# A change to a kernel

A Trainium2 kernel in raw Bass. Each change is traced through the code before it is run; then its result is given, and at the end why.

## The inputs

From the reference program:

~~~python
D_MODEL = 1024
BATCH = 1
SEQ = 512
DEPTH = 2
CHUNK = 64
Q_BLOCK = 128
EPS = 1e-6
ROPE_THETA = 10000.0
CONV_DIM = D_MODEL
CONV_W = 3
SSD_HEADS = 16
SSD_HEAD_DIM = 64
SSD_DIM = SSD_HEADS * SSD_HEAD_DIM
SSD_GROUPS = 2
SSD_STATE = 64
SSD_CONV_W = 4
SSD_CONV_DIM = SSD_DIM + 2 * SSD_GROUPS * SSD_STATE
IN_EVEN = 3 * CONV_DIM + SSD_DIM + SSD_CONV_DIM + SSD_HEADS
MIX_EVEN = CONV_DIM + SSD_DIM
DIFF_HEADS = 8
DIFF_HEAD_DIM = 64
D_FF = 2816
N_EXPERTS = 8
TOP_K = 2
MOE_BLOCK = 128
N_EVEN = (DEPTH + 1) // 2
N_ODD = DEPTH // 2
kernel_name = "hybrid_conv_ssd_diffattn_moe_trunk"
~~~

The reference program's inputs, by name, type and shape:

~~~text
x: float32 [1, 512, 1024]
even_norm_mix: float32 [1, 1024]
even_w_in: float32 [1, 1024, 5392]
even_conv_w: float32 [1, 3, 1024]
ssd_conv_w: float32 [1, 4, 1280]
ssd_conv_b: float32 [1, 1280]
ssd_dt_bias: float32 [1, 16]
ssd_a_log: float32 [1, 16]
ssd_d: float32 [1, 16]
ssd_norm_g: float32 [1, 1024]
even_w_out: float32 [1, 2048, 1024]
even_norm_ffn: float32 [1, 1024]
ffn_w_gate: float32 [1, 1024, 2816]
ffn_w_up: float32 [1, 1024, 2816]
ffn_w_down: float32 [1, 2816, 1024]
odd_norm_mix: float32 [1, 1024]
attn_w_qkv: float32 [1, 1024, 3072]
attn_q_norm: float32 [1, 64]
attn_k_norm: float32 [1, 64]
attn_lambda_q1: float32 [1, 64]
attn_lambda_k1: float32 [1, 64]
attn_lambda_q2: float32 [1, 64]
attn_lambda_k2: float32 [1, 64]
attn_sub_norm: float32 [1, 128]
attn_w_o: float32 [1, 1024, 1024]
odd_norm_ffn: float32 [1, 1024]
moe_w_router: float32 [1, 1024, 8]
moe_w_gate: float32 [1, 8, 1024, 2816]
moe_w_up: float32 [1, 8, 1024, 2816]
moe_w_down: float32 [1, 8, 2816, 1024]
~~~

## The kernel

This version passes the check below. Parts that the changes do not touch are left out, as marked.

~~~python
import math
import numpy as np
import concourse.bass as bass
from concourse import mybir
F32 = mybir.dt.float32
F32R = mybir.dt.float32r
BF16 = mybir.dt.bfloat16
I32 = mybir.dt.int32
U32 = mybir.dt.uint32
ALU = mybir.AluOpType
ACT = mybir.ActivationFunctionType
AX = mybir.AxisListType
P = 128
# ... lines 14 to 37 left out
GROUP = 32
# ... lines 39 to 41 left out
WIDE = E - SMALL
# ... lines 43 to 48 left out
S_CHUNKS = 6
S_RAW = 8
# ... lines 51 to 75 left out
def build_trunk(nc, t, h_slots):
# ... lines 77 to 118 left out
    w_dt = cbm[:].rearrange("p a (b c) -> p (a b) c", c=GROUP)
# ... lines 120 to 154 left out
    ps = nc.alloc_psum_tensor("ps", [P, 8, 512], F32)
# ... lines 156 to 160 left out
    def sem(name):
        sems[name] = nc.alloc_semaphore(name)
        return sems[name]
    unit_in = [sem(f"unit_in{i}") for i in range(RAW_SLOTS)]
    hi_done, lo_done, unit_used = sem("hi_done"), sem("lo_done"), sem("unit_used")
    landed = [sem(f"landed{i}") for i in range(S_RAW)]
    x_in, feat_in = landed[0:NT], landed[NT:S_RAW]
# ... lines 168 to 221 left out
    for half in range(2):
# ... lines 223 to 233 left out
    for s, at in enumerate((scratch, scratch + 24576, NT * D * 4 + 24576, NT * D * 4)):
# ... lines 235 to 237 left out
        w_slots.append((wg, wu, wd))
    assert o <= NT * D * 4 + 24576
    gate_in, up_in, down_in = ([sem(f"{name}_in{s}") for s in range(WSLOTS)] for name in ("wg", "wu", "wd"))
    w_router, o = place("w_router", [P, KD, GROUP], F32, scratch + 57344)
# ... lines 242 to 330 left out
    def _(pe):
# ... lines 332 to 342 left out
        def token_out(g, u0, depth, source, between=None, tiles=range(NT)):
# ... lines 344 to 576 left out
        for k in range(KD):
            g = slice(GROUP * (k % 4), GROUP * (k % 4) + GROUP)
# ... lines 579 to 677 left out
        for half in range(2):
# ... lines 679 to 790 left out
        def route(tt):
            pe.wait_ge(hT_made, 2 * tt + (2 if tt < NT - 1 else 1))
            for k in range(KD):
                if tt == NT - 1 and k == 4:
                    pe.wait_ge(hT_last, 1)
                g = slice(GROUP * (k % 4), GROUP * (k % 4) + GROUP)
# ... lines 797 to 829 left out
    def _(act):
# ... lines 831 to 849 left out
        def turned_high(n, hi, u0, scale=1.0, last_two=None):
# ... lines 851 to 900 left out
        def silu_xbc(f):
            act.wait_ge(xbc_conv, f + 1)
            act.activation(xbcT[:, f, :], xbc_acc[:, f % 2, :], ACT.Silu).then_inc(xbc_silu, 1)
# ... lines 904 to 906 left out
        for g in range(2):
# ... lines 908 to 911 left out
            for tt in range(NT):
                act.activation(zs[:, tt, 512 * g:512 * g + 512], ps[:, 4 * g + tt, :], ACT.Silu,
# ... lines 914 to 962 left out
        for half in range(2):
            u0 = U_FF + half * FF_HALF
            for f in range(HALF_FT):
# ... lines 966 to 969 left out
                act.activation(ff_gate[:, n % 2, :], ps[:, HID_BANK[half] + 2 * (n % 2), :], ACT.Silu).then_inc(ff_silu, 1)
# ... lines 971 to 1170 left out
        for half in range(2):
# ... lines 1172 to 1335 left out
        half = slice(64, P)
# ... lines 1337 to 1455 left out
        for half in range(2):
# ... lines 1457 to 1645 left out
def build_experts(nc, out, h_slots, acc_evac, soft_end, x_sb, sem, place, ps, gain, gain_in, ident, ones, t_incl, stat,
# ... lines 1647 to 1662 left out
    y_rows, o = place("y_rows_sb", [P, D], F32, o)
    y_rows2, o = place("y_rows2_sb", [P, D], F32, o)
    assert o <= 8 * NT * D * 4
    first_info, o2 = place("first_info", [P, 2, INFO], F32, soft_end)
    pass_info, o2 = place("pass_info", [P, 4, 2], F32, o2)
    rest_info, o2 = place("rest_info", [P, 4, 2], F32, o2)
    out_rows = out[0]
    last_rows, _ = place("last_rows", [P, D], F32, scratch + 65536 - D * 4)
    last_sums, _ = place("last_sums", [P, D], F32, 5 * NT * D * 4 + 2 * D * 4)
    place_no, o3 = place("place_no", [P, CAP], F32, scratch + 49152)
    pick, _ = place("pick", [P, NT, CAP], F32, o3)
    w_home = (scratch, scratch + 24576, NT * D * 4 + 24576, NT * D * 4)
    s_home = [w_home[i // 3] + 8192 * (i % 3) for i in range(6)] + [0, 8192]
    s_raw = [place(f"s_raw{i}", [P, 2, 1024], F32, s_home[i])[0] for i in range(S_RAW)]
    s_hi = [place(f"s_hi{i}", [P, 1024], F32R, w_home[2 + i // 3] + 8192 * (i % 3))[0] for i in range(S_HL)]
    s_lo = [place(f"s_lo{i}", [P, 1024], F32R, w_home[2 + i // 3] + 8192 * (i % 3) + 4096)[0] for i in range(S_HL)]
    s_silu, o_s = place("s_silu", [P, 2, 512], F32, 4 * NT * D * 4)
    s_hid, o_s = place("s_hid", [P, 2, 512], F32, o_s)
    xT_rest, o_s = place("xT_rest", [P, KD, CAP2], F32, o_s)
    assert o_s <= 4 * NT * D * 4 + 2 * KD * CAP * 4
    s_hid_hi, o_s = place("s_hid_hi", [P, 2, 512], F32R, o_hid)
    s_hid_lo, o_s = place("s_hid_lo", [P, 2, 512], F32R, o_s)
    s_x1_hi, o_s = place("s_x1_hi", [P, KD, P], F32R, o_s)
    rest_silu, o_s = place("rest_silu", [P, 2, P], F32, o_s)
    rest_hid, o_s = place("rest_hid", [P, P], F32, o_s)
    rest_hidT, o_s = place("rest_hidT", [P, 2, P], F32, o_s)
    assert o_s <= o_hid + (FT + 2) * CAP * 4
    s_x1_lo, _ = place("s_x1_lo", [P, KD, P], F32R, scratch + 65536 - D * 4)
    s_x0_hi, o_s = place("s_x0_hi", [P, KD, P], F32R, 8 * NT * D * 4)
    s_x0_lo, _ = place("s_x0_lo", [P, KD, P], F32R, o_s)
    s_x_hi, s_x_lo = (s_x0_hi, s_x1_hi), (s_x0_lo, s_x1_lo)
    def cut(lo, n):
        return rt[:, lo:lo + n]
    table_spare, logits, tops = cut(8, 4), cut(16, 32), cut(48, 32)
    chosen, onehot = cut(80, 8), cut(96, 64)
    sel, rank, cnt = cut(160, 32), cut(192, 32), cut(224, 8)
    more, end, first_more = cut(232, 8), cut(240, 8), cut(248, 8)
    slot_f, gate, iota_e, iota_w, ones8 = cut(256, 8), cut(264, 8), cut(272, 8), cut(280, 16), cut(296, 8)
    key, sorted_key = cut(304, 8), cut(312, 8)
    work, gdiff = cut(320, 64), cut(384, 12)
    pass_e, pos = cut(400, 8), cut(416, 8)
    width_e, base_e, delta_e, over = cut(424, 8), cut(432, 8), cut(440, 8), cut(600, 32)
    steps, first_e, back_no = cut(448, 128), cut(88, 8), cut(632, 8)
    swap, keep, top_g, mine = cut(576, 4), cut(580, 4), cut(584, 8), cut(592, 4)
    slot_i, extra_i = idx[:, 0:8], idx[:, 16:17]
    token_f, part_no, extra_no, lower = cut(396, 4), cut(596, 1), cut(597, 1), cut(598, 1)
    gate_diff, gate_exp, sel_made, ranked = sem("gate_diff"), sem("gate_exp"), sem("sel_made"), sem("ranked")
    routing, scattered = sem("routing"), sem("scattered")
    ORDER_MADE, EXTRAS_MADE, SLOTS_MADE = 1, 2, 3
    rows_got, pool_step = sem("rows_got"), sem("pool_step")
    x_turned, x_copied, xT_made = sem("x_turned"), sem("x_copied"), sem("xT_made")
    tile_done, silu_done, hid_made = sem("tile_done"), sem("silu_done"), sem("hid_made")
    down_done, acc_read = sem("down_done"), sem("acc_read")
    y_turned, y_copied = sem("y_turned"), sem("y_copied")
    first_in, info_got = sem("first_in"), sem("info_got")
    out_begun, sums_got, sums_made, sums_stored = sem("out_begun"), sem("sums_got"), sem("sums_made"), sem("sums_stored")
    places_ready, picks_made, picked = sem("places_ready"), sem("picks_made"), sem("picked")
    xT_started = sem("xT_started")
# ... lines 1721 to 1727 stand in the diff
    def infos_through(w):
        return 2 * min(w, RESTS) + max(0, w - RESTS)
    def sums_through(w):
        return 2 * min(w, RESTS) + max(0, min(w, E - 1) - RESTS)
    def small_x_turned(t):
        return 2 * WIDE + 1 + t + min(t, 1)
    def main_uses(s):
        return (WIDE * ROUNDS - s + WSLOTS - 1) // WSLOTS
    def extra_uses(s):
        return (ROUNDS - s + WSLOTS - 1) // WSLOTS
    def chunk_units(r):
        return 4 if r < S_CHUNKS - 1 else FT % 4
    def gate_unit(t, r):
        return t * S_UNITS + sum(2 * chunk_units(q) + (chunk_units(q - 1) if q else 0) for q in range(r))
    def up_unit(t, r):
# ... lines 1743 to 1751 stand in the diff
        return 6 if t == 0 else 6 + r % 2
    def same_banks(t, r):
        return (t == 0 and r > 0) or (t == 1 and r <= 2)
    def wait_low(eng, u):
        eng.wait_ge(s_low, u + 1)
    def low_part(eng, u):
        eng.wait_ge(s_high, u + 1)
        return eng.tensor_tensor(s_lo[u % S_HL][:], s_raw[u // 2 % S_RAW][:, u % 2, :], s_hi[u % S_HL][:].bitcast(F32),
                                 ALU.subtract)
    def n_extra(eng):
        return eng.value_load(extra_i[0:1, :], min_val=0, max_val=EXTRA)
    @block.sync
    def _(sp):
        def load_rows(w):
            sp.dma_start(x_rows[:], h_slots[bass.ds(w * CAP, P), :]).then_inc(rows_got, 16)
            sp.dma_start(x_rows2[0:CAP2, :], h_slots[bass.ds(w * CAP + P, CAP2), :]).then_inc(rows_got, 16)
        def load_small_rows(w):
            sp.dma_start(x_rows[:], h_slots[w * CAP:w * CAP + P, :]).then_inc(rows_got, 16)
        def load_small(t):
            w = WIDE + t
            e = sp.value_load(pass_t[0:1, 0, w:w + 1], min_val=0, max_val=E - 1)
            w_gate, w_up, w_down = t_moe
            def load(u, src, n):
                q = u // 2
                if q in (0, 3):
                    sp.wait_ge(down_done, WIDE * ROUNDS - 3 + q // 3)
# ... lines 1778 to 1784 stand in the diff
                             src.rearrange("(k p) n -> p k n", p=P)).then_inc(s_in[q % S_RAW], 16)
            for r in range(S_CHUNKS):
                c = slice(512 * r, min(512 * r + 512, FT * P))
                for u0, weight in ((gate_unit(t, r), w_gate), (up_unit(t, r), w_up)):
                    if r < S_CHUNKS - 1:
                        load(u0, weight[e, 0:D // 2, c], 512)
                        load(u0 + 2, weight[e, D // 2:D, c], 512)
                    else:
                        load(u0, weight[e, :, c], 256)
                for q in ((r - 1,) if 1 <= r < S_CHUNKS - 1 else (r - 1, r) if r else ()):
                    for i in range(0, chunk_units(q), 2):
                        b = 4 * q + i
                        load(down_unit(t, q) + i, w_down[e, b * P:(b + 2) * P, :], D)
                if r == 0 and t + 1 < SMALL:
                    sp.wait_ge(x_turned, small_x_turned(t))
                    sp.wait_ge(info_got, infos_through(w + 1))
                    load_small_rows(w + 1)
        sp.wait_ge(routing, ORDER_MADE)
        for w in range(WIDE):
            e = sp.value_load(pass_t[0:1, 0, w:w + 1], min_val=0, max_val=E - 1)
            for r in range(ROUNDS):
                u = w * ROUNDS + r
                if u >= WSLOTS:
                    sp.wait_ge(down_done, u - WSLOTS + 1)
                load_expert_hidden(sp, e, r, u % WSLOTS)
                if r:
                    load_expert_down(sp, e, r - 1, (u - 1) % WSLOTS)
                if r == ROUNDS - 1:
                    load_expert_down(sp, e, r, u % WSLOTS)
                if r == (WSLOTS if w else WSLOTS + 2):
                    if w == 0:
                        sp.wait_ge(scattered, 16 * 2 * NT)
                        sp.dma_start(first_info[:, 0, :], h_slots[0:P, D:ROW]).then_inc(first_in, 16)
                        sp.dma_start(first_info[0:CAP2, 1, :], h_slots[P:CAP, D:ROW]).then_inc(first_in, 16)
                    else:
                        sp.wait_ge(info_got, infos_through(w + 1))
                    sp.wait_ge(x_turned, w * 2 + 2)
                    load_rows(w + 1)
                if w == 1 and r < NT:
                    if r == 0:
                        sp.wait_ge(acc_evac, 48)
                    sp.dma_start(out_rows[r * P:(r + 1) * P, :], x_sb[:, r, :]).then_inc(out_begun, 16)
        for t in range(SMALL):
            load_small(t)
        sp.wait_ge(routing, EXTRAS_MADE)
        n = n_extra(sp)
        with sp.Fori(0, EXTRA) as x:
            with sp.If(x < n):
                e = sp.value_load(pass_t[0:1, 0, bass.ds(x + E, 1)], min_val=0, max_val=E - 1)
                sp.wait_ge(x_turned, x * 2 + (2 * RESTS + SMALL - 1))
                sp.wait_ge(info_got, x * 2 + infos_through(E))
                load_rows(x + E)
                sp.wait_ge(s_used, SMALL * S_UNITS)
                for r in range(ROUNDS):
                    sp.wait_ge(down_done, x * ROUNDS + (WIDE * ROUNDS + max(0, r - WSLOTS + 1)))
                    load_expert_hidden(sp, e, r, r % WSLOTS)
                    load_expert_down(sp, e, r, r % WSLOTS)
        sp.wait_ge(sums_stored, n * 32 + rows_through(E))
        sp.sem_inc(pool_step, 1)
    @block.tensor
    def _(pe):
# ... lines 1846 to 1858 left out
        for bank in range(3):
# ... lines 1860 to 1868 left out
        def turn_x_main():
            for k in range(KD):
                mm = pe.transpose(ps[:, 6 + k // 4, (k % 4) * P:(k % 4 + 1) * P], x_rows[:, k * P:(k + 1) * P],
                                  ident[:])
            mm.then_inc(x_turned, 1)
        def turn_x_rest(bank=6):
# ... lines 1875 to 1878 left out
        def turn_y(lo, n, bank=6):
# ... lines 1880 to 1882 left out
        def hidden_tile(f, bank, s, width, first=False):
# ... lines 1884 to 1898 left out
        def main_pass(w, width):
            def hidden(f):
                u, g = w * ROUNDS + f // 2, w * FT + f
                s = u % WSLOTS
                if f % 2 == 0:
                    pe.wait_ge(gate_in[s], 16 * (u // WSLOTS + 1))
                    pe.wait_ge(up_in[s], 16 * (u // WSLOTS + 1))
                if g >= 3:
                    pe.wait_ge(hid_made, g - 2)
                hidden_tile(f, 3 + g % 3, s, width, g == 0)
            def down_round(r):
                u = w * ROUNDS + r
                pe.wait_ge(hid_made, w * FT + 2 * r + 2)
                pe.wait_ge(down_in[u % WSLOTS], 16 * (u // WSLOTS + 1))
                down(r, u % WSLOTS, width)
            if w:
                pe.wait_ge(xT_made, w + 1)
            else:
                pe.wait_ge(xT_started, 2)
            for r in range(ROUNDS):
                if r == 8:
                    if w + 1 < WIDE:
                        pe.wait_ge(x_copied, w * 2 + 3)
                    else:
                        pe.wait_ge(s_x_low, 2)
                hidden(2 * r)
                hidden(2 * r + 1)
                if r == 1 and w >= 1:
                    pe.wait_ge(acc_read, w)
                    pe.wait_ge(x_copied, w * 2 + 2)
                    turn_y(0, P)
                if r == 2 and w >= 1:
                    pe.wait_ge(y_copied, w * 2 - 1)
                    turn_y(P, CAP2)
                if r == 6:
                    if w >= 1:
                        pe.wait_ge(y_copied, w * 2)
                    pe.wait_ge(rows_got, 32 * (w + 1))
                    turn_x_main()
                if r == 8:
                    turn_x_rest()
                if r >= 1:
                    down_round(r - 1)
            down_round(ROUNDS - 1)
        def small_pass(t):
            xh, xl = s_x_hi[t % 2], s_x_lo[t % 2]
            def products(out, sh, sl, u, cut, first, last):
                wh, wl = s_hi[u % S_HL][:, cut], s_lo[u % S_HL][:, cut]
                pe.matmul(out, sh, wh, start=first, stop=False, skip_group_check=True)
                pe.matmul(out, sh, wl, start=False, stop=False, skip_group_check=True)
                return pe.matmul(out, sl, wh, start=False, stop=last, skip_group_check=True)
            def rest_hidden(u0, r, half):
                n = 512 if r < S_CHUNKS - 1 else 256
                for i in range(chunk_units(r)):
                    for j in range(1024 // n):
                        k = 1024 // n * i + j
                        for c in range(n // P):
# ... lines 1956 to 1962 stand in the diff
                        mm = pe.matmul(ps[GROUP * c:GROUP * c + GROUP, 2, 0:256],
# ... lines 1964 to 1971 stand in the diff
                    wait_low(pe, u0 + i)
                    for j in range(per):
# ... lines 1974 to 1985 stand in the diff
            def turn_hidden(r):
                g = t * S_CHUNKS + r
                pe.wait_ge(s_hid_made, g + 1)
                if g >= 2:
                    pe.wait_ge(s_hid_low, g - 1)
                if r == 2 or r == 3:
# ... lines 1992 to 1997 stand in the diff
                mm.then_inc(s_hid_turned, 1)
            def down_rows(r, then=None):
                g = t * S_CHUNKS + r
                pe.wait_ge(s_hid_low, g + 1)
                u0 = down_unit(t, r)
                for i in range(chunk_units(r)):
                    wait_low(pe, u0 + i)
                    c = slice(i * P, (i + 1) * P)
# ... lines 2006 to 2013 stand in the diff
            pe.wait_ge(s_x_low, 2 * t + 2)
            if t == 0:
                pe.wait_ge(x_copied, 2 * WIDE + 1)
            for r in range(S_CHUNKS):
                g = t * S_CHUNKS + r
                gate_bank, up_bank = chunk_banks(t, r)
                if same_banks(t, r):
                    pe.wait_ge(s_silu_done, g)
                elif g >= 2:
# ... lines 2023 to 2029 stand in the diff
                if same_banks(t, r):
# ... lines 2031 to 2037 stand in the diff
                if t == 0 and r == 1:
                    pe.wait_ge(y_copied, 2 * WIDE)
                if r == 2 and 0 < t < SMALL - 1:
                    pe.wait_ge(rows_got, 32 * WIDE + 16 * (t + 1))
                    pe.wait_ge(s_hid_low, g)
                    turn_x_main()
                if r == 1:
                    if t >= 1:
# ... lines 2046 to 2056 stand in the diff
            small_pass(t)
        def extra_pass(x):
            pe.wait_ge(s_y_copied, 2 * SMALL)
            pe.wait_ge(rows_got, x * 32 + (32 * RESTS + 16 * (SMALL - 1)))
            pe.wait_ge(y_copied, x * 2 + 2 * RESTS)
            turn_x_main()
            turn_x_rest(3)
            pe.wait_ge(xT_made, x + (WIDE + 1))
            for r in range(ROUNDS):
                s = r % WSLOTS
                there = x * (16 * extra_uses(s)) + 16 * (main_uses(s) + r // WSLOTS + 1)
                pe.wait_ge(gate_in[s], there)
                pe.wait_ge(up_in[s], there)
                for f in (2 * r, 2 * r + 1):
                    if f >= 3:
                        pe.wait_ge(hid_made, x * FT + (WIDE * FT + f - 2))
                    hidden_tile(f, 3 + f % 3, s, CAP)
                pe.wait_ge(hid_made, x * FT + (WIDE * FT + 2 * r + 2))
                pe.wait_ge(down_in[s], there)
                down(r, s, CAP)
            pe.wait_ge(acc_read, x + (WIDE + 1))
            turn_y(0, P)
            turn_y(P, CAP2, 3)
        pe.wait_ge(routing, EXTRAS_MADE)
        n = n_extra(pe)
        with pe.Fori(0, EXTRA) as x:
            with pe.If(x < n):
                extra_pass(x)
    @block.scalar
    def _(act):
        act.wait_ge(gate_diff, 1)
        act.activation(gdiff[:, 4:8], gdiff[:, 0:4], ACT.Exp).then_inc(gate_exp, 1)
        act.activation(table_spare, gdiff[:, 0:4], ACT.Silu)
        for b in range(2):
            act.wait_ge(picked, b + 1)
            act.activation(xT[:, 3 * b:3 * b + 3, :], ps[:, b, 0:3 * CAP].rearrange("p (a b) -> p a b", a=3),
                           ACT.Copy).then_inc(xT_started, 1)
        def gate_act(f, bank):
            act.activation(silu_g[:, f % 2, :], ps[:, bank, 0:CAP], ACT.Silu).then_inc(silu_done, 1)
        def copy_y(dst, rows, gates, bank=6):
            for h in range(2):
                ins = act.activation(dst[0:rows, 512 * h:512 * h + 512], ps[0:rows, bank + h, :], ACT.Copy,
                                     scale=gates[0:rows, :])
            ins.then_inc(y_copied, 1)
        def copy_wide_main(w, bank=6):
            act.wait_ge(y_turned, 2 * w + 1)
            act.wait_ge(info_got, infos_through(w + 1))
            if w >= 1:
                act.wait_ge(sums_made, 2 * w - 1)
            copy_y(y_rows, P, pass_info[:, w % 3, 1:2], bank)
        def copy_wide_rest(w, bank=6):
            act.wait_ge(y_turned, 2 * w + 2)
            if w >= 1:
                act.wait_ge(sums_made, 2 * w)
            copy_y(y_rows2, CAP2, rest_info[:, w % 3, 1:2], bank)
        def small_x_high(t):
            act.wait_ge(x_turned, small_x_turned(t))
            for h in range(2):
                act.activation(s_x_hi[t % 2][:, 4 * h:4 * h + 4, :], ps[:, 6 + h, :].rearrange("p (a b) -> p a b", a=4),
                               ACT.Copy).then_inc(s_x_high, 1)
        made = [0]
        def high_parts(upto):
            while made[0] <= min(upto, SMALL * S_UNITS - 1):
                u = made[0]
                q = u // 2
                act.wait_ge(s_in[q % S_RAW], 16 * (q // S_RAW + 2))
                if u in (0, 3):
                    act.wait_ge(down_done, WIDE * ROUNDS - 1 + u // 3)
                if u >= S_HL:
                    act.wait_ge(s_used, u - S_HL + 1)
                act.activation(s_hi[u % S_HL][:], s_raw[q % S_RAW][:, u % 2, :], ACT.Copy).then_inc(s_high, 1)
                made[0] += 1
        def small_pass(t):
            def hidden_high(r):
                g = t * S_CHUNKS + r
                n = chunk_units(r) * P
                act.wait_ge(s_hid_turned, g + 1)
                if t == 0:
# ... lines 2135 to 2140 stand in the diff
                high_parts(up_unit(t, r) - 1 + S_AHEAD)
                if r == 0 and t >= 1:
                    small_y_copy(t - 1, y_rows)
                if r >= 1:
                    hidden_high(r - 1)
                act.wait_ge(s_used, up_unit(t, r))
                if g >= 2:
                    act.wait_ge(s_hid_made, g - 1)
                act.activation(s_silu[:, r % 2, 0:n], ps[:, chunk_banks(t, r)[0], 0:n], ACT.Silu).then_inc(s_silu_done, 1)
# ... lines 2150 to 2175 stand in the diff
            ins.then_inc(y_copied, 1)
            act.wait_ge(y_copied, 2 * WIDE + 1)
            act.activation(y_rows2[0:CAP2, :], y_rows2[0:CAP2, :], ACT.Copy, scale=rest_info[0:CAP2, WIDE % 3, 1:2]
                           ).then_inc(y_copied, 1)
        def small_y_copy(t, dst):
            w = WIDE + t
            act.wait_ge(s_used, (t + 1) * S_UNITS)
            act.wait_ge(info_got, infos_through(w + 1))
            if w < E - 1:
                act.wait_ge(sums_made, sums_through(w))
            for h in range(2):
                act.activation(dst[:, 512 * h:512 * h + 512], ps[:, h, :], ACT.Copy,
                               scale=pass_info[:, w % 3, 1:2]).then_inc(s_y_copied, 1)
        for w in range(WIDE):
            for f in range(FT):
                g = w * FT + f
                act.wait_ge(tile_done, g + 1)
                if g >= 2:
                    act.wait_ge(hid_made, g - 1)
                gate_act(f, 3 + g % 3)
                if f == 4 and w >= 1:
                    copy_wide_main(w - 1)
                if f == 6 and w >= 1:
                    copy_wide_rest(w - 1)
                if f == 14 and w + 1 == WIDE:
                    small_x_high(0)
        for t in range(SMALL):
            small_pass(t)
        small_y_copy(SMALL - 1, last_rows)
        act.wait_ge(routing, EXTRAS_MADE)
        n = n_extra(act)
        with act.Fori(0, EXTRA) as x:
            with act.If(x < n):
                for f in range(FT):
                    act.wait_ge(tile_done, x * FT + (WIDE * FT + f + 1))
                    act.wait_ge(hid_made, x * FT + (WIDE * FT + f - 1))
                    gate_act(f, 3 + f % 3)
                act.wait_ge(y_turned, x * 2 + (2 * WIDE + 1))
                act.wait_ge(info_got, x * 2 + (infos_through(E) + 2))
                act.wait_ge(sums_made, x * 2 + sums_through(E))
                copy_y(y_rows, P, pass_info[:, 3, 1:2])
                act.wait_ge(y_turned, x * 2 + (2 * WIDE + 2))
                copy_y(y_rows2, CAP2, rest_info[:, 3, 1:2], 3)
    @block.gpsimd
    def _(pool):
        pool.iota(place_no[:], [[1, CAP]], base=1, channel_multiplier=0, allow_small_or_imprecise_dtypes=True)
        pool.drain().then_inc(places_ready, 1)
        pool.wait_ge(routing, SLOTS_MADE)
        pool.wait_ge(tile_done, 5)
        for j in range(2 * NT):
            pool.indirect_dma_start(h_slots, bass.IndirectOffsetOnAxis(ap=slot_i[:, j:j + 1], axis=0),
                                    h_tok[:, j % NT, :], None).then_inc(scattered, 16)
        def token_of(rows, i, n):
            return bass.IndirectOffsetOnAxis(ap=rows[0:n, i, 0:1].bitcast(I32), axis=0)
        def fetch(sums, rows, i, n):
            pool.indirect_dma_start(sums[0:n, :], None, out_rows, token_of(rows, i, n), bounds_check=SEQ - 1,
                                    oob_is_err=False).then_inc(sums_got, 16)
        def send(sums, rows, i, n):
# ... lines 2234 to 2286 left out
    def _(dve):
# ... lines 2288 to 2404 left out
                dve.tensor_tensor(part, g, flags, ALU.mult)
        dve.drain()
        for k in range(2):
            dve.tensor_tensor(gate[:, 4 * k:4 * k + 4], work[:, 8 * k:8 * k + 4], work[:, 8 * k + 4:8 * k + 8], ALU.add)
        dve.memset(extra_no, -float(E * CAP))
        dve.memset(h_tok[:, :, D:ROW], 0.0)
        dve.drain()
        for c, v in enumerate((token_f, gate[:, 4:8])):
            dve.tensor_copy(h_tok[:, :, D + c], v)
        dve.tensor_tensor(h_tok[:, :, D + 2], gate[:, 0:4], gate[:, 4:8], ALU.subtract)
        dve.tensor_copy(h_tok[:, :, D + 3], chosen[:, 0:4])
        dve.drain().then_inc(routing, 1)
        def read_info(dst, i, rows, n, first_slot):
            if isinstance(first_slot, int):
                dve.tensor_scalar(lower[0:n, :], rows[0:n, 3:4], -float(first_slot), part_no[0:n, :], ALU.add, ALU.is_equal)
            else:
                dve.tensor_scalar(lower[0:n, :], rows[0:n, 3:4], first_slot[0:n, :], part_no[0:n, :], ALU.add, ALU.is_equal)
            dve.tensor_scalar(dst[0:n, i, 0:1].bitcast(I32), rows[0:n, 0:1], NO_TOKEN, None, ALU.add)
            dve.drain()
            dve.scalar_tensor_tensor(dst[0:n, i, 1:2], rows[0:n, 2:3], lower[0:n, :], rows[0:n, 1:2], ALU.mult, ALU.add)
            dve.drain().then_inc(info_got, 1)
        def main_info(w):
            if w >= 3:
                dve.wait_ge(sums_stored, rows_through(w - 2))
            read_info(pass_info, w % 3, x_rows[:, D:ROW], P, w * CAP)
        def rest_of_info(w):
            read_info(rest_info, w % 3, x_rows2[:, D:ROW], CAP2, w * CAP + P)
        def weigh_up(f, bank):
            dve.tensor_tensor(hid[:, f, :], ps[:, bank, CAP:2 * CAP], silu_g[:, f % 2, :], ALU.mult
                              ).then_inc(hid_made, 1)
        def copy_x_main(dst):
            for h in range(2):
                ins = dve.tensor_copy(dst[:, 4 * h:4 * h + 4, 0:P],
                                      ps[:, 6 + h, :].rearrange("p (a b) -> p a b", a=4))
            ins.then_inc(x_copied, 1)
        def copy_x_rest(dst, bank=6):
            return dve.tensor_copy(dst[:, :, P:CAP], ps[:, bank, 0:KD * CAP2].rearrange("p (a b) -> p a b", a=KD))
        def copy_acc():
            for b in range(3):
                m = min(3, KD - 3 * b)
                dve.tensor_copy(yT[:, 3 * b:3 * b + m, :], ps[:, b, 0:m * CAP].rearrange("p (a b) -> p a b", a=m))
            dve.drain().then_inc(acc_read, 1)
        def small_x_low(t):
            for h in range(2):
                dve.wait_ge(s_x_high, 2 * t + h + 1)
                dve.tensor_tensor(s_x_lo[t % 2][:, 4 * h:4 * h + 4, :], ps[:, 6 + h, :].rearrange("p (a b) -> p a b", a=4),
                                  s_x_hi[t % 2][:, 4 * h:4 * h + 4, :].bitcast(F32), ALU.subtract).then_inc(s_x_low, 1)
        made = [0]
        def low_parts(upto):
            while made[0] <= min(upto, SMALL * S_UNITS - 1):
                u = made[0]
                low_part(dve, u).then_inc(s_low, 1)
                made[0] += 1
        def small_pass(t):
            def hidden_low(r):
                g = t * S_CHUNKS + r
                n = chunk_units(r) * P
# ... lines 2462 to 2467 stand in the diff
                if t == 0 and r == 0:
                    low_parts(2)
                    dve.wait_ge(down_done, WIDE * ROUNDS)
                    copy_acc()
                low_parts(up_unit(t, r) - 1 + S_AHEAD)
                if r >= 1:
                    hidden_low(r - 1)
                low_parts(up_unit(t, r) + chunk_units(r) - 1 + S_AHEAD)
                dve.wait_ge(s_used, up_unit(t, r) + chunk_units(r))
# ... lines 2477 to 2496 stand in the diff
        def add_last_rows():
            dve.wait_ge(last_got, 16)
            for h in range(2):
                dve.wait_ge(s_y_copied, 2 * (SMALL - 1) + h + 1)
                c = slice(512 * h, 512 * h + 512)
                dve.tensor_tensor(last_sums[:, c], last_rows[:, c], last_sums[:, c], ALU.add).then_inc(last_made, 1)
        for w in range(WIDE):
            for f in range(FT):
                g = w * FT + f
                dve.wait_ge(silu_done, g + 1)
                weigh_up(f, 3 + g % 3)
                if f == 14 and w + 1 < WIDE:
                    dve.wait_ge(x_turned, w * 2 + 3)
                    copy_x_main(xT_next)
                    if w == 0:
                        dve.wait_ge(first_in, 32)
                        read_info(pass_info, 0, first_info[:, 0, :], P, 0)
                        read_info(rest_info, 0, first_info[:, 1, :], CAP2, P)
                    main_info(w + 1)
                if f == 14 and w + 1 == WIDE:
                    small_x_low(0)
                    main_info(WIDE)
                if f == 18:
                    dve.wait_ge(x_turned, w * 2 + 4)
                    if w + 1 < WIDE:
                        copy_x_rest(xT_next).then_inc(x_copied, 1)
                    else:
                        dve.tensor_copy(xT_rest[:], ps[:, 6, 0:KD * CAP2].rearrange("p (a b) -> p a b", a=KD)
                                        ).then_inc(x_copied, 1)
                    rest_of_info(w + 1)
            if w + 1 < WIDE:
                dve.drain()
                dve.tensor_copy(xT[:], xT_next[:]).then_inc(xT_made, 1)
                dve.wait_ge(down_done, (w + 1) * ROUNDS)
                copy_acc()
        for t in range(SMALL):
            small_pass(t)
        n = n_extra(dve)
        with dve.Fori(0, EXTRA) as x:
            with dve.If(x < n):
                dve.wait_ge(x_turned, x * 2 + (2 * RESTS + SMALL))
                copy_x_main(xT)
                dve.wait_ge(x_turned, x * 2 + (2 * RESTS + SMALL + 1))
                copy_x_rest(xT, 3).then_inc(x_copied, 1)
                dve.drain().then_inc(xT_made, 1)
                dve.wait_ge(sums_stored, x * 32 + rows_through(E - 1))
                read_info(pass_info, 3, x_rows[:, D:ROW], P, extra_no)
                dve.tensor_scalar(extra_no, extra_no, -float(P), None, ALU.add)
                dve.drain()
                read_info(rest_info, 3, x_rows2[:, D:ROW], CAP2, extra_no)
                dve.tensor_scalar(extra_no, extra_no, -float(CAP2), None, ALU.add)
                dve.drain()
                for f in range(FT):
                    dve.wait_ge(silu_done, x * FT + (WIDE * FT + f + 1))
                    weigh_up(f, 3 + f % 3)
                dve.wait_ge(down_done, x * ROUNDS + (WIDE + 1) * ROUNDS)
                copy_acc()
        add_last_rows()
    block.__exit__(None, None, None)
INPUTS = ["x", "even_norm_mix", "even_w_in", "even_conv_w", "ssd_conv_w", "ssd_conv_b", "ssd_dt_bias", "ssd_a_log",
          "ssd_d", "ssd_norm_g", "even_w_out", "even_norm_ffn", "ffn_w_gate", "ffn_w_up", "ffn_w_down",
# ... lines 2558 to 2589 left out
~~~

## The check

Each version is built for the chip and then run in the instruction-level simulator with its race detector on. The run must end, and the outputs must be finite and agree with the reference within bounds. A version can fail by a data race, a semaphore race, a deadlock, NaN or inf, wrong values, a read of memory that it has not written, or a refusal by the build. The simulator fills memory that was never written with NaN and refuses most reads of bytes that still belong to an earlier tile.

## Change 1, to the kernel above

~~~diff
--- before.py
+++ after.py
@@ -1721,7 +1721,8 @@
     s_high, s_low, s_used = sem("s_high"), sem("s_low"), sem("s_used")
     s_x_high, s_x_low = sem("s_x_high"), sem("s_x_low")
     s_silu_done, s_hid_made, s_hid_turned = sem("s_silu_done"), sem("s_hid_made"), sem("s_hid_turned")
-    s_hid_high, s_hid_low, rest_silu_done = sem("s_hid_high"), sem("s_hid_low"), sem("rest_silu_done")
+    s_hid_high, s_hid_low = sem("s_hid_high"), sem("s_hid_low")
+    rest_done, rest_silu_done, rest_made = sem("rest_done"), sem("rest_silu_done"), sem("rest_made")
     s_y_copied, last_got, last_made = sem("s_y_copied"), sem("last_got"), sem("last_made")
     def rows_through(w):
         return 32 * min(w, RESTS) + 16 * max(0, w - RESTS)
@@ -1743,9 +1744,14 @@
         return gate_unit(t, r) + chunk_units(r)
     def down_unit(t, r):
         return up_unit(t, r + 1) + chunk_units(r + 1) if r + 1 < S_CHUNKS else (t + 1) * S_UNITS - chunk_units(r)
-    def chunk_end(u):
-        ends = [f(0, r) + chunk_units(r) for r in range(S_CHUNKS) for f in (up_unit, down_unit)]
-        return min(e for e in ends if e > u)
+    def rest_runs_through(u):
+        parts = []
+        for r in range(S_CHUNKS):
+            parts += [gate_unit(0, r), up_unit(0, r)]
+            if 1 <= r < S_CHUNKS - 1:
+                parts.append(down_unit(0, r - 1))
+        parts += [down_unit(0, S_CHUNKS - 2), down_unit(0, S_CHUNKS - 1)]
+        return 1 + parts.index(max(p for p in parts if p <= u))
     def chunk_banks(t, r):
         return (4, 5) if t == 0 or r % 2 == 0 or (t, r) == (1, 1) else (2, 3)
     def turned_bank(t, r):
@@ -1778,7 +1784,7 @@
                 if q == 6:
                     sp.wait_ge(out_begun, 16 * NT)
                 if q >= S_RAW and 2 * (q - S_RAW) < S_UNITS:
-                    sp.wait_ge(s_used, chunk_end(2 * (q - S_RAW)))
+                    sp.wait_ge(rest_done, rest_runs_through(2 * (q - S_RAW)))
                 elif q >= S_RAW:
                     wait_low(sp, 2 * (q - S_RAW) + 1)
                 sp.dma_start(s_raw[q % S_RAW][:].rearrange("p a (b n) -> p (a b) n", n=n),
@@ -1956,7 +1962,7 @@
                             mm = pe.matmul(ps[GROUP * c:GROUP * c + GROUP, (3, 7)[half], 0:P], xT_rest[:, k, :],
                                            s_raw[(u0 + i) // 2 % S_RAW][:, i % 2, n * j + P * c:n * j + P * c + P],
                                            start=(k == 0), stop=(k == KD - 1), skip_group_check=True)
-                return mm
+                mm.then_inc(rest_done, 1)
             def rest_down(u0, r):
                 for f in range(chunk_units(r)):
                     for c in range(4):
@@ -1964,8 +1970,14 @@
                                        rest_hidT[:, r % 2, GROUP * f:GROUP * f + GROUP],
                                        s_raw[(u0 + f) // 2 % S_RAW][:, f % 2, 256 * c:256 * c + 256],
                                        start=(r == 0 and f == 0), stop=(4 * r + f == FT - 1), skip_group_check=True)
-                return mm
-            def hidden_cols(u0, r, bank, half, then=None):
+                mm.then_inc(rest_done, 1)
+            def rest_gate_and_up(r):
+                if r:
+                    pe.wait_ge(rest_made, r)
+                    pe.wait_ge(s_hid_high, r)
+                rest_hidden(gate_unit(t, r), r, 0)
+                rest_hidden(up_unit(t, r), r, 1)
+            def hidden_cols(u0, r, bank, then=None):
                 n = 512 if r < S_CHUNKS - 1 else 256
                 per = 1024 // n
                 for i in range(chunk_units(r)):
@@ -1974,12 +1986,6 @@
                         k = per * i + j
                         mm = products(ps[:, bank, 0:n], xh[:, k, :], xl[:, k, :], u0 + i, slice(n * j, n * j + n),
                                       k == 0, k == KD - 1)
-                    if t == 0 and half and i == chunk_units(r) - 1:
-                        if r:
-                            pe.wait_ge(rest_silu_done, r)
-                            pe.wait_ge(s_hid_high, r)
-                        rest_hidden(gate_unit(t, r), r, 0)
-                        mm = rest_hidden(u0, r, 1)
                     mm.then_inc(s_used, 1)
                     if then and i == (chunk_units(r) - 1 if t == 0 else min(2, chunk_units(r) - 1)):
                         then()
@@ -1992,6 +1998,7 @@
                     pe.wait_ge(s_x_low, 2 * min(t + 2, SMALL))
                 if t == 0:
                     m = GROUP * chunk_units(r)
+                    pe.wait_ge(rest_made, r + 1)
                     pe.transpose(ps[:, 3, 2 * P:2 * P + m], rest_hid[0:m, :], ident[0:m, 0:m])
                 for b in range(chunk_units(r)):
                     mm = pe.transpose(ps[:, turned_bank(t, r), b * P:(b + 1) * P], s_hid[:, r % 2, b * P:(b + 1) * P], ident[:])
@@ -2006,8 +2013,6 @@
                     for h in range(2):
                         mm = products(ps[:, h, :], s_hid_hi[:, r % 2, c], s_hid_lo[:, r % 2, c], u0 + i,
                                       slice(512 * h, 512 * h + 512), r == 0 and i == 0, 4 * r + i == FT - 1)
-                    if t == 0 and i == chunk_units(r) - 1:
-                        mm = rest_down(u0, r)
                     mm.then_inc(s_used, 1)
                     if then and i == 1:
                         then()
@@ -2023,7 +2028,7 @@
                     pe.wait_ge(s_silu_done, g - 1)
                 if t == 1 and r == 3:
                     pe.wait_ge(y_copied, 2 * WIDE + 1)
-                hidden_cols(gate_unit(t, r), r, gate_bank, 0, (lambda: turn_hidden(r - 1)) if r else None)
+                hidden_cols(gate_unit(t, r), r, gate_bank, (lambda: turn_hidden(r - 1)) if r else None)
                 if t == 0 and r == 1:
                     pe.wait_ge(y_copied, 2 * WIDE - 1)
                     turn_y(P, CAP2, 0)
@@ -2031,7 +2036,9 @@
                     pe.wait_ge(s_hid_made, g)
                 elif g >= 2:
                     pe.wait_ge(s_hid_made, g - 1)
-                hidden_cols(up_unit(t, r), r, up_bank, 1)
+                hidden_cols(up_unit(t, r), r, up_bank)
+                if t == 0 and r in (0, S_CHUNKS - 1):
+                    rest_gate_and_up(r)
                 if t == 0 and r == 0:
                     pe.wait_ge(acc_read, WIDE)
                     turn_y(0, P, 0)
@@ -2046,11 +2053,17 @@
                         pe.wait_ge(s_y_copied, 2 * t)
                 if r >= 1:
                     down_rows(r - 1, (lambda: turn_hidden(r)) if r == S_CHUNKS - 1 else None)
+                if t == 0 and 1 <= r < S_CHUNKS - 1:
+                    rest_gate_and_up(r)
+                    rest_down(down_unit(t, r - 1), r - 1)
                 if t == 0 and r == 2:
                     pe.wait_ge(rows_got, 32 * WIDE + 16)
                     pe.wait_ge(s_hid_made, 3)
                     turn_x_main()
             down_rows(S_CHUNKS - 1)
+            if t == 0:
+                for r in (S_CHUNKS - 2, S_CHUNKS - 1):
+                    rest_down(down_unit(t, r), r)
         for w in range(WIDE):
             main_pass(w, FREE)
         for t in range(SMALL):
@@ -2135,6 +2148,10 @@
                     m = GROUP * chunk_units(r)
                     act.activation(rest_hidT[:, r % 2, 0:m], ps[:, 3, 2 * P:2 * P + m], ACT.Copy)
                 act.activation(s_hid_hi[:, r % 2, 0:n], ps[:, turned_bank(t, r), 0:n], ACT.Copy).then_inc(s_hid_high, 1)
+            def silu_of_rest(r):
+                m = GROUP * chunk_units(r)
+                act.wait_ge(rest_done, rest_runs_through(up_unit(t, r)))
+                act.activation(rest_silu[0:m, r % 2, :], ps[0:m, 3, 0:P], ACT.Silu).then_inc(rest_silu_done, 1)
             for r in range(S_CHUNKS):
                 g = t * S_CHUNKS + r
                 n = 512 if r < S_CHUNKS - 1 else 256
@@ -2150,26 +2167,27 @@
                 if t == 0 and r == 1:
                     copy_wide_rest(WIDE - 1, 0)
                 high_parts(up_unit(t, r) + chunk_units(r) - 1 + S_AHEAD)
-                if t == 0:
-                    m = GROUP * chunk_units(r)
-                    act.wait_ge(s_used, up_unit(t, r) + chunk_units(r))
-                    act.activation(rest_silu[0:m, r % 2, :], ps[0:m, 3, 0:P], ACT.Silu).then_inc(rest_silu_done, 1)
                 if t == 1 and r == 1:
                     rest_y_copy()
                 if t == 0 and r == 0:
                     copy_wide_main(WIDE - 1, 0)
                 if r == 2 and 0 < t < SMALL - 1:
                     small_x_high(t + 1)
+                if t == 0 and r in (0, S_CHUNKS - 1):
+                    silu_of_rest(r)
                 if r == S_CHUNKS - 1:
                     high_parts(down_unit(t, r - 1) + S_AHEAD)
                     hidden_high(r)
                 if r >= 1:
                     high_parts(down_unit(t, r - 1) + chunk_units(r - 1) - 1 + S_AHEAD)
+                if t == 0 and 1 <= r < S_CHUNKS - 1:
+                    silu_of_rest(r)
                 if t == 0 and r == 2:
                     small_x_high(1)
         def rest_y_copy():
             act.wait_ge(info_got, infos_through(RESTS))
             act.wait_ge(sums_made, 2 * WIDE)
+            act.wait_ge(rest_done, 3 * S_CHUNKS)
             for c in range(4):
                 ins = act.activation(y_rows2[0:GROUP, 256 * c:256 * c + 256], ps[GROUP * c:GROUP * c + GROUP, 2, 0:256],
                                      ACT.Copy)
@@ -2462,6 +2480,12 @@
                 dve.wait_ge(s_hid_high, g + 1)
                 dve.tensor_tensor(s_hid_lo[:, r % 2, 0:n], ps[:, turned_bank(t, r), 0:n], s_hid_hi[:, r % 2, 0:n].bitcast(F32),
                                   ALU.subtract).then_inc(s_hid_low, 1)
+            def weigh_rest(r):
+                m = GROUP * chunk_units(r)
+                dve.wait_ge(rest_silu_done, r + 1)
+                if r:
+                    dve.wait_ge(s_hid_turned, r)
+                dve.tensor_tensor(rest_hid[0:m, :], ps[0:m, 7, 0:P], rest_silu[0:m, r % 2, :], ALU.mult).then_inc(rest_made, 1)
             for r in range(S_CHUNKS):
                 g = t * S_CHUNKS + r
                 n = 512 if r < S_CHUNKS - 1 else 256
@@ -2477,20 +2501,20 @@
                 dve.wait_ge(s_silu_done, g + 1)
                 if g >= 2:
                     dve.wait_ge(s_hid_turned, g - 1)
-                if t == 0:
-                    m = GROUP * chunk_units(r)
-                    dve.wait_ge(rest_silu_done, r + 1)
-                    dve.tensor_tensor(rest_hid[0:m, :], ps[0:m, 7, 0:P], rest_silu[0:m, r % 2, :], ALU.mult)
                 dve.tensor_tensor(s_hid[:, r % 2, 0:n], ps[:, chunk_banks(t, r)[1], 0:n], s_silu[:, r % 2, 0:n], ALU.mult
                                   ).then_inc(s_hid_made, 1)
                 if r == 2 and 0 < t < SMALL - 1:
                     small_x_low(t + 1)
                     main_info(WIDE + t + 1)
+                if t == 0 and r in (0, S_CHUNKS - 1):
+                    weigh_rest(r)
                 if r == S_CHUNKS - 1:
                     low_parts(down_unit(t, r - 1) + S_AHEAD)
                     hidden_low(r)
                 if r >= 1:
                     low_parts(down_unit(t, r - 1) + chunk_units(r - 1) - 1 + S_AHEAD)
+                if t == 0 and 1 <= r < S_CHUNKS - 1:
+                    weigh_rest(r)
                 if t == 0 and r == 2:
                     small_x_low(1)
                     main_info(WIDE + 1)
~~~

### Trace

1. The hunks in order.
 - Semaphores: `rest_done` and `rest_made` are added beside `rest_silu_done`.
 - `chunk_end` is replaced by `rest_runs_through(u)`.
 - SP: reuse of `s_raw` for q = 8..40 waits on `rest_done` instead of `s_used`.
 - PE: `rest_hidden` and `rest_down` increment `rest_done`. `rest_gate_and_up` is new (banks 3 and 7, waits `rest_made`, `s_hid_high`). `hidden_cols` loses `half`.
 - PE `turn_hidden` waits `rest_made, r + 1`. `down_rows` loses its rest part. For r = 1 to 4 the rest calls move behind `down_rows(r - 1)` (bank 2 for `rest_down`).
 - ACT: `silu_of_rest` (bank 3 to `rest_silu`) moves later; `rest_y_copy` waits `rest_done, 3 * S_CHUNKS`.
 - DVE: `weigh_rest` (bank 7 and `rest_silu` to `rest_hid`) moves behind the `s_hid_made` increment.

2. Does `rest_runs_through` count as PE increments? With FT = 22 (D_FF 2816 / 128), units are gate0 0, up0 4, gate1 8, up1 12, down0 16, gate2 20, up2 24, down1 28, up to gate5 56, up5 58, down4 60, down5 64. PE increments: r=0 gives 1, 2; r=1 gives 3, 4 and 5 (down0); r=2 gives 6, 7, 8; r=4 ends at 14; r=5 gives 15, 16; the tail gives 17, 18. The list has 2 + 4*3 + 2 + 2 = 18 entries in the same order, so it closes, and `3 * S_CHUNKS` = 18 is the last one.

3. Is an `s_raw` slot free when `rest_done` reaches its part? q=8 waits for 1, which is rest gate0. PE issued that after `hidden_cols` had waited on `s_low` for units 0..3, so the high and low parts had read the slot. q=16 waits for 5 (`rest_down(0)`), behind `down_rows(0)`. q=40 waits for 18. Each rest part follows its own main part on PE, and matmuls complete in program order per the Trainium skill's TensorE page. This closes.

4. Can the later release deadlock? `S_AHEAD` is in left-out lines; the `s_hi` homes allow at most 6 slots, so 6 is taken as the worst case. ACT in r=1 runs `high_parts(19 + 6)`: u=25 needs q=12, which needs `rest_done` 3. PE reaches that after units 16..19 (made earlier in the same loop), with `rest_made` 1 and `s_hid_high` 1 already given. In r=2, u=37 needs q=18 and count 6, under the same conditions. In r=5, u=66 needs q=33 and count 13, given in r=4. In t=1 r=0, u=79 needs q=39 and count 17, in PE's tail, which waits on nothing further from that ACT point. No cycle.

5. Does `turn_hidden` now hang on `rest_made`? `turn_hidden(0)` (r=1) needs 1, from `weigh_rest(0)` in DVE's r=0. `turn_hidden(5)`, inside `down_rows(4)`, needs 6. PE issued `rest_gate_and_up(5)` before it, and ACT's `silu_of_rest(5)` and DVE's `weigh_rest(5)` stand before their high or low parts for down4 + `S_AHEAD`. `weigh_rest(5)` waits `s_hid_turned` 5, from gate5's callback. It closes.

6. Small buffers. `rest_hidT[r % 2]`: `rest_down(r - 1)` ends iteration r; the slot is rewritten by `hidden_high(r + 1)`, behind `turn_hidden(r + 1)`, later on PE. Slots 0 and 1 hold r=4 and r=5 for the tail. Its first read is covered by `s_hid_low` in `down_rows`. `rest_hid` is rewritten only after `s_hid_turned, r`. `rest_silu` is read before `rest_made`. All close.

7. Bank 3: the gate sums for r overwrite a region whose silu was read (`rest_made, r`), and `s_hid_high, r` covers ACT's read of columns 256 onward. `turn_hidden` writes bank 3 only after `rest_made, r + 1`, so after ACT's silu read. Bank 2 is read by `rest_y_copy` after 18, and t=1 r=3 waits `y_copied`. Closed.

8. Bank 7 has a second writer at t=0. `turn_x_main` does `ps[:, 6 + k // 4, (k % 4) * P:...]`, so k = 4..7 write bank 7, columns 0..511. For t=0, r=2, PE now issues: `down_rows(1)`; `rest_gate_and_up(2)`, whose up half writes `ps[32c.., 7, 0:P]`; `rest_down(1)`; `wait_ge(rows_got, 32 * WIDE + 16)`; `wait_ge(s_hid_made, 3)`; `turn_x_main()`. What holds the transpose until DVE has read bank 7?

9. Before the change, DVE did the `rest_hid` multiply from `ps[0:m, 7, 0:P]` and then the `s_hid` multiply that incremented `s_hid_made`. On that strict FIFO engine, `s_hid_made` >= 3 stood behind the read for r=2. Now DVE in r=2 increments `s_hid_made` to 3, runs `low_parts(31 + S_AHEAD)`, and only then runs `weigh_rest(2)`, which waits `rest_silu_done` 3. That needs ACT's `wait_ge(rest_done, 7)`, after PE's rest up2. So `s_hid_made` 3 is independent of the bank 7 read.

10. Does another wait order it? `rows_got` comes from SP's `load_small_rows(WIDE + 1)`, issued after chunk 0's loads on `x_turned` and `info_got` of earlier work. `rest_made, 2` and `s_hid_high, 2`, waited in `rest_gate_and_up(2)`, concern r=1. `rest_down(1)` contains no wait. The first wait for `rest_made` 3 is `turn_hidden(2)` in r=3, after `turn_x_main`. Nothing orders the transposes into bank 7, columns 0..127, with DVE's `ps[0:m, 7, 0:P]` for r=2 (m = 128).

11. Only the length of `rest_down(1)` (16 matmuls of 256 columns) separates the sides. ACT must first finish `high_parts` through 31 + `S_AHEAD`, possibly on a raw tile released only by rest gate2 (u=36, q=18), before its silu. The transposes may therefore land first and replace up sums by x values, or collide: the PSUM page says a TensorE write and a VectorE read of one bank and quadrant at once raise `PSUM_COLLISION`.

12. The reverse side: `rest_gate_and_up(3)` rewrites bank 7 after `turn_hidden(2)` waited `s_x_low` 4, so `small_x_low(1)` is done. Bank 6 still closes, since `hidden_low(1)` precedes `s_hid_made` 3 on DVE. `turn_x_main` for t >= 1 meets no rest work.

13. Counts, raw slots and the other banks hold. The one fault is the missing order between `turn_x_main` at t=0, r=2 and `weigh_rest(2)` on bank 7, absent on every schedule. Wrong values could follow, but the unordered access is met first. The forecast is a data race.

Verdict before the run: it fails with a data race (chance of passing: 4 in 100).

### Result

The version failed with a data race.

~~~text
PsumBankConflict: PSUM bank conflict (core 0): DVE READ(ps) and the earlier PE WRITE(ps) both use PSUM bank 7, partitions 0-31, and nothing orders them: the earlier instruction is PE instruction #7278 and engine DVE is only synchronized with PE instructions through #7254.
Prior Instruction I-13488 :  PE Matmult out=[dt.float32@ps_set+3968:[[4096, 128], [1, 128]]] in=[dt.float32@ident_59_set:[[128, 128], [1, 128]], dt.float32@x_rows_8963_set+896:[[1032, 128], [1, 128]]] start_tensor_calc=True stop_tensor_calc=True is_transpose=True tile_size=(128, 128) tile_position=(0, 0)  update:S[x_turned]++1
Current Instruction I-18531 : DVE TensorTensor wait:S[s_hid_turned]>=2 out=[dt.float32@rest_hid_9001_set:[[128, 128], [1, 128]]] in=[dt.float32@ps_set+3584:[[4096, 128], [1, 128]], dt.float32@rest_silu_9000_set:[[256, 128], [1, 128]]] op=AluOpType.mult  update:S[rest_made]++1
~~~

## Trying a fix

Steps 8 to 10 found it: PE #7278 is the last transpose of `turn_x_main` (`ps_set+3968`, bank 7), and the DVE multiply waiting `s_hid_turned` >= 2 is `weigh_rest(2)`. PE must wait for `rest_made` 3 there, since the moved read no longer precedes `s_hid_made` 3.

~~~diff
--- before.py
+++ after.py
@@ -2060,4 +2060,5 @@
                     pe.wait_ge(rows_got, 32 * WIDE + 16)
                     pe.wait_ge(s_hid_made, 3)
+                    pe.wait_ge(rest_made, 3)
                     turn_x_main()
             down_rows(S_CHUNKS - 1)
~~~

The transposes now follow `weigh_rest(2)`'s read of bank 7. The new risk is a deadlock: `rest_made` 3 needs `rest_done` 7 and `s_hid_turned` 2, both issued earlier on PE, while `small_x_high(1)` and `small_x_low(1)` stand behind the read. With `S_AHEAD` at most 6, the parts ahead need `s_used` 32 and `rest_done` 6, both already given. Banks 2, 3 and 6 keep their order. Left-out lines are the remaining risk. Chance of passing: 90 in 100.

The patched version passed the check.

The run confirms the added wait, though not on a chip. It cures the fault: `rest_made` 3 follows the bank 7 read on DVE. It also follows the increment to `s_hid_made` 3, so the older wait there becomes redundant. Given up is the overlap of `weigh_rest(2)` with the x transposes and the gate products of r=3. The forecast guessed `S_AHEAD` and took `S_HL`, also left out, to be no smaller; the pass establishes neither value.

## Why change 1 failed

A count raised by a compute instruction orders the compute work that stands before its increment on the engine that gives it, and what that engine had waited for by then; it does not order what that engine does after the increment. Before the change, the bank 7 multiply stood before the `s_hid_made` increment, so one wait protected both banks that `turn_x_main` overwrites. Per the Trainium skill's PSUM page, a TensorE write and a VectorE read of one bank and quadrant at once raise `PSUM_COLLISION` and spoil data; an early transpose could also replace the up sums.

The trace in hindsight. Steps 8 to 10 decided it and hold: they found the second writer of bank 7, saw that `s_hid_made` 3 now precedes the read, and found no other wait.

Step 4 rested on a guess at `S_AHEAD`, whose value is left out. The failing run could not test its deadlock checks past the point of failure. The patched version keeps the same raw-slot waits and ended its run, which supports them.

To carry over. When a consumer is moved behind a semaphore increment on its own engine, list every wait on that semaphore and check whether it also protected memory that the consumer reads or writes, such as a PSUM bank reused by unrelated transposes.
